# A change to a kernel

A Trainium2 kernel in raw Bass for eight cores. Each change is traced through the code before it is run; then its result is given, and at the end why.

## The inputs

From the reference program:

~~~python
D_MODEL = 1024
BATCH = 8
SEQ = 2048
DEPTH = 1
D_CONF = D_MODEL // 2
D_SC = D_MODEL // 2
GROUP = 128
CONF_KERNEL = 31
SC_KERNEL = 3
N_BRANCH = 2
D_FF = int(math.ceil(8 * D_MODEL / 3 / 256) * 256)
D_IN = 2 * D_CONF + 3 * D_SC + N_BRANCH * D_MODEL
RMS_EPS = 1e-6
LN_EPS = 1e-5
kernel_name = "hybrid_conformer_shortconv_gated_adaln_block"
def setup_inputs(seed: int = 0) -> dict:
    key = jax.random.key(seed)
    ks = jax.random.split(key, 24)
    L, D = DEPTH, D_MODEL
    n = lambda k, shape, s: (jax.random.normal(k, shape, jnp.float32) * s)
    return {
        "x": n(ks[0], (BATCH, SEQ, D), 1.0),
        "c": n(ks[1], (BATCH, D), 1.0),
        "w_ada": n(ks[2], (L, D, 6 * D), 0.3 * D ** -0.5),
        "b_ada": n(ks[3], (L, 6 * D), 0.02),
        "norm1_g": 1.0 + n(ks[4], (L, D), 0.02),
        "w_in": n(ks[5], (L, D, D_IN), D ** -0.5),
        "b_glu": n(ks[6], (L, 2 * D_CONF), 0.02),
        "conf_dw_w": n(ks[7], (L, CONF_KERNEL, D_CONF), CONF_KERNEL ** -0.5),
        "conf_dw_b": n(ks[8], (L, D_CONF), 0.02),
        "conf_ln_g": 1.0 + n(ks[9], (L, D_CONF), 0.02),
        "conf_ln_b": n(ks[10], (L, D_CONF), 0.02),
        "conf_w_out": n(ks[11], (L, D_CONF, D), D_CONF ** -0.5),
        "conf_b_out": n(ks[12], (L, D), 0.02),
        "sc_dw_w": n(ks[13], (L, SC_KERNEL, D_SC), SC_KERNEL ** -0.5),
        "sc_w_out": n(ks[14], (L, D_SC, D), D_SC ** -0.5),
        "b_gate": n(ks[15], (L, N_BRANCH * D), 0.02),
        "w_o": n(ks[16], (L, D, D), D ** -0.5),
        "norm2_g": 1.0 + n(ks[17], (L, D), 0.02),
        "w_gu": n(ks[18], (L, D, 2 * D_FF), D ** -0.5),
        "w_down": n(ks[19], (L, D_FF, D), D_FF ** -0.5),
        "final_g": 1.0 + n(ks[20], (D,), 0.02),
    }
~~~

## The kernel

This version passes the check below. Parts that the changes do not touch are left out, as marked.

~~~python
from contextlib import ExitStack
import numpy as np
import concourse.bass as bass
import concourse.mybir as mybir
from concourse.bass_utils import run_bass_kernel_spmd
F32 = mybir.dt.float32
BF16 = mybir.dt.bfloat16
ALU = mybir.AluOpType
AF = mybir.ActivationFunctionType
ENGS = ("pe", "act", "dve", "pool", "sp")
NCORES = 8
S = 2048
TU = 512
NR = 4
KD = 8
KF = 22
NV = 260
FGROUPS = [(0, 4), (4, 10), (10, 16), (16, 22)]
C_BADA, C_G1, C_BGLU, C_DWB, C_LNG, C_LNB, C_CBO, C_BGATE, C_G2, C_GF, C_DWW, C_SCW, C_EPSR, C_EPSL = (
    0, 48, 56, 64, 68, 72, 76, 84, 100, 108, 116, 244, 256, 257)
class Buf:
    __slots__ = ("name", "w", "r", "lo", "hi", "ov", "excl")
    def __init__(self, name, lo=None, hi=None):
        self.name = name
        self.excl = False
        self.w = None
        self.r = {}
        self.lo = lo
        self.hi = hi
        self.ov = []
class Sched:
    def __init__(self, nc):
        self.nc = nc
        self.ops = {e: [] for e in ENGS}
        self.cnt = {e: 0 for e in ENGS}
        self.known = {e: {} for e in ENGS}
        self.sems = {}
        self.dma_cnt = {}
        self.ibufs = []
    def add_sem(self, key, handle):
        self.sems[key] = handle
    def buf(self, name, lo=None, hi=None):
        b = Buf(name, lo, hi)
        if lo is not None:
            for o in self.ibufs:
                if o.lo < hi and lo < o.hi:
                    o.ov.append(b)
                    b.ov.append(o)
            self.ibufs.append(b)
        return b
    def _need(self, eng, tok):
        if tok is None:
            return
        key, val = tok
        if key == "pe" and eng == "pe":
            return
        if self.known[eng].get(key, 0) >= val:
            return
        self.known[eng][key] = val
        h = self.sems[key]
        self.ops[eng].append(lambda e, h=h, val=val: e.wait_ge(h, val))
# ... lines 62 to 78 left out
    def _mark(self, tok, reads, writes):
        for b in reads:
            if b.r.get(tok[0], 0) < tok[1]:
                b.r[tok[0]] = tok[1]
        for b in writes:
            b.w = tok
            b.r = {}
    def op(self, eng, fn, reads=(), writes=()):
        self.deps(eng, reads, writes)
        self.cnt[eng] += 1
        tok = (eng, self.cnt[eng])
        h = self.sems[eng]
        self.ops[eng].append(lambda e, fn=fn, h=h: fn(e).then_inc(h, 1))
        self._mark(tok, reads, writes)
    def pe_group(self, fns, reads=(), writes=()):
        self.deps("pe", reads, writes)
        self.cnt["pe"] += 1
        tok = ("pe", self.cnt["pe"])
        h = self.sems["pe"]
        for f in fns[:-1]:
            self.ops["pe"].append(lambda e, f=f: f(e))
        self.ops["pe"].append(lambda e, f=fns[-1], h=h: f(e).then_inc(h, 1))
        self._mark(tok, reads, writes)
    def dma(self, eng, semkey, fn, reads=(), writes=()):
        self.deps(eng, reads, writes)
        self.dma_cnt[semkey] = self.dma_cnt.get(semkey, 0) + 16
        tok = (semkey, self.dma_cnt[semkey])
        h = self.sems[semkey]
        self.ops[eng].append(lambda e, fn=fn, h=h: fn(e).then_inc(h, 16))
        self._mark(tok, reads, writes)
        return tok
    def dma_group(self, eng, semkey, fns, reads=(), writes=()):
        self.deps(eng, reads, writes)
        h = self.sems[semkey]
        for fn in fns:
            self.dma_cnt[semkey] = self.dma_cnt.get(semkey, 0) + 16
            self.ops[eng].append(lambda e, fn=fn, h=h: fn(e).then_inc(h, 16))
        tok = (semkey, self.dma_cnt[semkey])
        self._mark(tok, reads, writes)
        return tok
    def wait_tok(self, eng, tok):
        self._need(eng, tok)
    def emit(self):
        with self.nc.Block() as block:
            @block.tensor
            def _(e):
                for f in self.ops["pe"]:
                    f(e)
            @block.scalar
            def _(e):
                for f in self.ops["act"]:
                    f(e)
            @block.vector
            def _(e):
                for f in self.ops["dve"]:
                    f(e)
            @block.gpsimd
            def _(e):
                for f in self.ops["pool"]:
                    f(e)
            @block.sync
            def _(e):
                for f in self.ops["sp"]:
                    f(e)
def build_nc():
    nc = bass.Bass("TRN2", target_bir_lowering=False)
    din = lambda n, s: nc.dram_tensor(n, s, F32, kind="ExternalInput").ap()
    xc_d = din("xc", [NR, 128, KD * TU])
    cb_d = din("cb", [128, 1024])
    wada_d = din("wada", [128, 48 * 1024])
# ... lines 149 to 153 left out
    out_d = nc.dram_tensor("outT", [1024, S], F32, kind="ExternalOutput").ap()
    with ExitStack() as st:
        NARENA = 53200
        arena = st.enter_context(nc.sbuf_tensor("arena", [128, NARENA], F32))
        ps = st.enter_context(nc.psum_tensor("ps", [128, 8 * TU], F32))
        sch = Sched(nc)
        for e in ENGS:
            sch.add_sem(e, st.enter_context(nc.semaphore("s_" + e)))
        def dsem(name):
            sch.add_sem(name, st.enter_context(nc.semaphore(name)))
            return name
        def f32ap(off, n):
            assert off % 4 == 0 and off + 4 * n <= NARENA * 4, (off, n)
            return arena[:, off // 4: off // 4 + n]
        def bfap(off, n):
            assert off % 4 == 0 and n % 2 == 0 and off + 2 * n <= NARENA * 4, (off, n)
            return arena[:, off // 4: off // 4 + n // 2].bitcast(BF16)
        O_XS, O_H, O_VEC, O_CST, O_MOD, O_GM, O_BP = 0, 65536, 98304, 99344, 100176, 100368, 100432
        M = 100480
# ... lines 173 to 180 left out
        B_xs = [[sch.buf("xs%d_%d" % (k, r), O_XS + (r * KD + k) * 2048, O_XS + (r * KD + k + 1) * 2048)
                 for r in range(NR)] for k in range(KD)]
        B_xq = [[sch.buf("xq%d_%d" % (k, q), O_XS + (3 * KD + k) * 2048 + q * 1024, O_XS + (3 * KD + k) * 2048 + q * 1024 + 1024)
                 for q in range(2)] for k in range(KD)]
        B_h = [[sch.buf("h%d_%d" % (k, r), O_H + (k * S + r * TU) * 2, O_H + (k * S + (r + 1) * TU) * 2)
                for r in range(NR)] for k in range(KD)]
        B_vec = sch.buf("vecs", O_VEC, O_VEC + NV * 4)
        B_cst = sch.buf("cst", O_CST, O_CST + 832)
# ... lines 189 to 191 left out
        def mbuf(name, off, nbytes):
            return sch.buf(name, M + off, M + off + nbytes)
        SLOT_OFF = {"A": 0, "B": 8192, "C": 65536, "D": 73728, "CWO": 97536, "SWO": 49280, "E": 49280, "F": 41088}
# ... lines 195 to 197 left out
        def xbuf(name, off, nbytes):
            return sch.buf(name, off, off + nbytes)
        UW, XW = 32 + S, 520
        O_U, O_X, O_ST, O_S = 0, 16640, 33280, 64768
        upad = bfap(O_U, 4 * UW)
        B_upad0 = [xbuf("upad%d" % j, O_U + j * UW * 2, 64) for j in range(4)]
        B_u = [[xbuf("u%d_%d" % (j, r), O_U + (j * UW + 32 + r * TU) * 2, TU * 2) for r in range(NR)] for j in range(4)]
        xsh = bfap(O_X, 16 * XW)
        B_xsh = xbuf("xsh", O_X, 16 * XW * 2)
        stap = bfap(O_ST, 128 * 32)
        B_stap = xbuf("stap", O_ST, 128 * 64)
        sbuf_s = bfap(M + O_S, 4 * S)
        B_s = [[mbuf("s%d_%d" % (j, r), O_S + (j * S + r * TU) * 2, TU * 2) for r in range(NR)] for j in range(4)]
        O_C32, O_CBF, O_CSQ, O_MEAN, O_SQV2, O_RSTD2 = 41472, 49664, 53760, 57856, 59904, 61952
        O_T1, O_SIG = 57472, 97536
# ... lines 213 to 226 left out
        orow = f32ap(O_CSQ, 128)[0:1, :]; B_orow = xbuf("orow", O_CSQ, 512)
        srow = f32ap(O_CBF, TU); B_srow = xbuf("srow", O_CBF, 2048)
        sel = f32ap(M + O_SMALL, 2); B_sel = mbuf("sel", O_SMALL, 8)
        shb = bfap(O_C32, 32 * KD); B_shb = xbuf("shb", O_C32, 64 * KD)
        bgl = f32ap(M + O_SMALL + 32, 8); B_bgl = mbuf("bgl", O_SMALL + 32, 32)
        O_RAW = ([O_H + 7 * 4096 + 2048] + [O_ST + i * 2048 for i in range(4)] + [O_CSQ + i * 2048 for i in range(5)] +
# ... lines 233 to 235 left out
        XST_OFF = [M + 16384, M + 32768, O_X, M + O_S]
        xst = [f32ap(o, KD * TU) for o in XST_OFF]
        B_xst = [[xbuf("xst%d_%d" % (r, k), XST_OFF[r] + k * 2048, 2048) for k in range(KD)] for r in range(NR)]
        sq1 = [bfap(O_C32 + i * 1024, TU) for i in range(8)]; B_sq1 = [xbuf("sq1_%d" % i, O_C32 + i * 1024, 1024) for i in range(8)]
        rs1 = [f32ap(M + O_RS1 + i * 2048, TU) for i in range(2)]; B_rs1 = [mbuf("rs1_%d" % i, O_RS1 + i * 2048, 2048) for i in range(2)]
        class NT:
            pass
        def norm_temps(base, sqbase, tag):
            t = NT()
            sqo = [o + i * 1024 for o in sqbase for i in range(8)]
            t.sq = [bfap(M + o, TU) for o in sqo]
            t.B_sq = [mbuf(tag + "sq%d" % i, o, 1024) for i, o in enumerate(sqo)]
            t.rstd = [f32ap(M + base + i * 2048, TU) for i in range(2)]
            t.B_rstd = [mbuf(tag + "rstd%d" % i, base + i * 2048, 2048) for i in range(2)]
            t.tmp = [f32ap(M + base + 4096 + i * 2048, TU) for i in range(2)]
            t.B_tmp = [mbuf(tag + "tmp%d" % i, base + 4096 + i * 2048, 2048) for i in range(2)]
            return t
        NT_N = norm_temps(94208, (86016, 102400), "n")
        NOT = 8
        ot_i = {"i": 0}
        otile_sem = [dsem("d_ot%d" % i) for i in range(NOT)]
        NT_F = norm_temps(94208, (86016, 102400), "f")
# ... lines 258 to 261 left out
        O_CVP, O_GCS, O_ACC, O_V = 16384, 32896, 36992, 81152
        CW = 2 + S
        cvp = [f32ap(M + O_CVP + i * 8256, CW) for i in range(2)]
        B_cvp0 = [mbuf("cvp0_%d" % i, O_CVP + i * 8256, 8) for i in range(2)]
        B_cvp = [[mbuf("cvp%d_%d" % (i, r), O_CVP + i * 8256 + (2 + r * TU) * 4, TU * 4) for r in range(NR)] for i in range(2)]
        gcs = [f32ap(M + O_GCS + i * 2048, TU) for i in range(2)]; B_gcs = [mbuf("gcs%d" % i, O_GCS + i * 2048, 2048) for i in range(2)]
        acc = [f32ap(M + O_ACC + i * 2048, TU) for i in range(2)]; B_acc = [mbuf("acc%d" % i, O_ACC + i * 2048, 2048) for i in range(2)]
        vbuf = bfap(M + O_V, 4 * S)
        B_v = [[mbuf("v%d_%d" % (j, r), O_V + (j * S + r * TU) * 2, TU * 2) for r in range(NR)] for j in range(4)]
        O_MIX, O_GSB, O_GY = 16384, 57472, 105728
        mixed = bfap(M + O_MIX, KD * S)
        B_mix = [[mbuf("mix%d_%d" % (m, r), O_MIX + (m * S + r * TU) * 2, TU * 2) for r in range(NR)] for m in range(KD)]
        gsb = [f32ap(M + O_GSB + i * 2048, TU) for i in range(2)]; B_gsb = [mbuf("gsb%d" % i, O_GSB + i * 2048, 2048) for i in range(2)]
        gy = [f32ap(M + O_GY + i * 2048, TU) for i in range(2)]; B_gy = [mbuf("gy%d" % i, O_GY + i * 2048, 2048) for i in range(2)]
        O_AB, O_SG = 16384, 81920
        abuf = [bfap(M + O_AB + g * 6 * 4096, 6 * S) for g in range(2)]
        B_ab = [[[mbuf("ab%d_%d_%d" % (g, jj, r), O_AB + g * 24576 + (jj * S + r * TU) * 2, TU * 2) for r in range(NR)]
                 for jj in range(6)] for g in range(2)]
        sg = [f32ap(M + O_SG + i * 2048, TU) for i in range(2)]; B_sg = [mbuf("sg%d" % i, O_SG + i * 2048, 2048) for i in range(2)]
        bank = [ps[:, b * TU:(b + 1) * TU] for b in range(8)]
        B_bank = [sch.buf("bank%d" % b) for b in range(8)]
# ... lines 283 to 285 left out
        def next_bank():
            b = ring["i"] % 6
            ring["i"] += 1
            return b
        def R(r):
            return slice(r * TU, (r + 1) * TU)
        def vcol(c):
            return vecs[:, c:c + 1]
        def ACT(out, in_, func, reads, writes, bias=None, scale=None):
            kw = {}
            if bias is not None:
                kw["bias"] = bias
            if scale is not None:
                kw["scale"] = scale
            sch.op("act", lambda e: e.activation(out=out, in_=in_, func=func, **kw), reads=reads, writes=writes)
        def TT(out, in0, in1, op, reads, writes, eng="dve"):
            sch.op(eng, lambda e: e.tensor_tensor(out=out, in0=in0, in1=in1, op=op), reads=reads, writes=writes)
        def STT(out, in0, scalar, in1, op0, op1, reads, writes, accum_out=None):
            if accum_out is None:
                sch.op("dve", lambda e: e.scalar_tensor_tensor(out=out, in0=in0, scalar=scalar, in1=in1, op0=op0, op1=op1),
                       reads=reads, writes=writes)
            else:
                sch.op("dve", lambda e: e.scalar_tensor_tensor(out=out, in0=in0, scalar=scalar, in1=in1, op0=op0, op1=op1,
                                                               accum_out=accum_out), reads=reads, writes=writes)
        def TS(out, in0, scalar1, op0, reads, writes):
            sch.op("dve", lambda e: e.tensor_scalar(out=out, in0=in0, scalar1=scalar1, scalar2=None, op0=op0),
                   reads=reads, writes=writes)
        def MM(b, pairs, reads):
            fns = []
            n = len(pairs)
            for i, (lt, rh) in enumerate(pairs):
                fns.append(lambda e, lt=lt, rh=rh, i=i: e.matmul(bank[b], lhsT=lt, rhs=rh, start=(i == 0), stop=(i == n - 1)))
            sch.pe_group(fns, reads=reads, writes=[B_bank[b]])
        def load_slot(slot, src, ncols=4096):
            dst = slot_ap[slot][:, 0:ncols]
            return sch.dma("pool", slot_sem[slot], lambda e: e.dma_start(out=dst, in_=src), writes=[slot_buf[slot]])
        s_vec, s_cst, s_cb = dsem("d_vec"), dsem("d_cst"), dsem("d_cb")
        s_x = [[dsem("d_x%d_%d" % (r, q)) for q in range(2)] for r in range(NR)]
        s_w8h = [[dsem("d_w8h%d_%d" % (i, q)) for q in range(2)] for i in range(3)]
        B_slh = [[mbuf("slh%d_%d" % (i, q), SLOT_OFF["ABE"[i]] + q * 4096, 4096) for q in range(2)] for i in range(3)]
        outT3 = out_d.rearrange("(k p) t -> p k t", p=128)
        def load_x(r, q):
            h = 4 * TU
            return sch.dma("sp", s_x[r][q], lambda e: e.dma_start(out=xst[r][:, q * h:(q + 1) * h], in_=xc_d[r][:, q * h:(q + 1) * h]),
                           writes=[B_xst[r][k] for k in range(q * 4, q * 4 + 4)])
        def load_half(i, q):
            dst = slot_ap["ABE"[i]][:, q * 2048:(q + 1) * 2048]
            return sch.dma("pool", s_w8h[i][q], lambda e: e.dma_start(out=dst, in_=w8_d[i][:, q * 2048:(q + 1) * 2048]),
                           writes=[B_slh[i][q]])
        sch.op("dve", lambda e: e.memset(orow, 1.0), writes=[B_orow])
        for u in range(2):
            for hh in range(2):
                sch.op("dve", lambda e, u=u, hh=hh: e.memset(sel[64 * hh:64 * hh + 64, u:u + 1], 1.0 / 32.0 if u == hh else 0.0), writes=[B_sel])
        sch.dma("sp", s_cb, lambda e: e.dma_start(out=crow, in_=cb_d[0:1, :]), writes=[B_crow])
        sch.dma("sp", s_vec, lambda e: e.dma_start(out=vecs, in_=vecs_d), writes=[B_vec])
# ... lines 341 to 343 left out
        def build_stap():
            o3 = stap.rearrange("p (q c) -> p q c", c=32)
            wj = vecs[:, C_DWW:C_DWW + 128]
            i3 = bass.AP(ident32.tensor, ident32.offset, [list(ident32.ap[0]), [0, 128], [1, 32]])
            w3 = bass.AP(wj.tensor, wj.offset, [list(wj.ap[0]), [1, 128], [0, 32]])
            sch.op("dve", lambda e: e.tensor_tensor(out=o3, in0=i3, in1=w3, op=ALU.mult),
                   reads=[B_cst, B_vec], writes=[B_stap])
        s_xsh = dsem("d_xsh")
        def load_xsh(r):
            fns = []
            for i in range(4):
                for p in range(4):
                    c0 = 24 + r * TU - 8 * p
                    dst = xsh[32 * p:32 * p + 32, :].rearrange("p (j c) -> p j c", j=4)[:, :, i * XW:(i + 1) * XW]
                    src = upad[32 * i:32 * i + 32, :].rearrange("p (j c) -> p j c", j=4)[:, :, c0:c0 + XW]
                    fns.append(lambda e, dst=dst, src=src: e.dma_start(out=dst, in_=src))
            return sch.dma_group("sp", s_xsh, fns, reads=[B_u[j][r] for j in range(4)] +
                          [(B_u[j][r - 1] if r > 0 else B_upad0[j]) for j in range(4)], writes=[B_xsh])
        for q in range(2):
            MM(q, [(orow, crow[:, q * 512:(q + 1) * 512])], [B_orow, B_crow])
            ACT(cact[:, q * 512:(q + 1) * 512], bank[q], AF.Silu, [B_bank[q]], [B_cact])
        sch.op("dve", lambda e: e.memset(mod, 0.0), writes=[B_mod])
        STT(bp1, vecs[:, C_BADA + 8:C_BADA + 16], 1.0, vecs[:, C_G1:C_G1 + 8], ALU.add, ALU.mult, [B_vec], [B_bp1])
        def ada_finish(lo, hi):
            TT(mod[:, lo:hi], mod[:, lo:hi], vecs[:, C_BADA + lo:C_BADA + hi], ALU.add, [B_mod, B_vec], [B_mod])
# ... lines 369 to 371 left out
        def crit_load(n):
            i = n % KD
            return sch.dma("sp", wada_sem[i], lambda e: e.dma_start(out=wada[i], in_=wada_d[:, n * 1024:(n + 1) * 1024]), writes=[B_wada[i]])
        def crit_scale(k):
            STT(wada[k], wada[k], 1.0, cact, ALU.mult, ALU.mult, [B_wada[k], B_cact], [B_wada[k], B_sc[k]], accum_out=mod[:, 8 + k:9 + k])
            STT(gm[:, k:k + 1], mod[:, 8 + k:9 + k], vecs[:, C_G1 + k:C_G1 + k + 1], bp1[:, k:k + 1], ALU.mult, ALU.add,
                [B_sc[k], B_bp1, B_vec], [B_gmc[k]])
        def crit_shift(k):
            STT(wada[k], wada[k], 1.0, cact, ALU.mult, ALU.mult, [B_wada[k], B_cact], [B_wada[k], B_sh[k]], accum_out=mod[:, k:k + 1])
            TT(mod[:, k:k + 1], mod[:, k:k + 1], vecs[:, C_BADA + k:C_BADA + k + 1], ALU.add, [B_sh[k], B_vec], [B_sh[k]])
        def in_sq(r, dve=()):
            for k in range(KD):
                xk = xst[r][:, k * TU:(k + 1) * TU]
                if k in dve:
                    TT(sq1[k], xk, xk, ALU.mult, [B_xst[r][k]], [B_sq1[k]])
                else:
                    ACT(sq1[k], xk, AF.Square, [B_xst[r][k]], [B_sq1[k]])
        def in_red(r, b):
            fns = [lambda e, k=k: e.matmul(bank[b], lhsT=ones_d, rhs=sq1[k], start=(k == 0), stop=(k == KD - 1))
                   for k in range(KD)]
            sch.pe_group(fns, reads=list(B_sq1) + [B_cst], writes=[B_bank[b]])
            ACT(rs1[r % 2], bank[b], AF.Ln, [B_bank[b], B_vec], [B_rs1[r % 2]], bias=vcol(C_EPSR))
            ACT(rs1[r % 2], rs1[r % 2], AF.Exp, [B_rs1[r % 2]], [B_rs1[r % 2]], scale=-0.5)
        def in_tmp(r, k):
            xk = xst[r][:, k * TU:(k + 1) * TU]
            TT(xk, xk, rs1[r % 2], ALU.mult, [B_xst[r][k], B_rs1[r % 2]], [B_xst[r][k]])
        def in_hs(r, k):
            out = hbuf[:, k * S + r * TU: k * S + (r + 1) * TU]
            ACT(out, xst[r][:, k * TU:(k + 1) * TU], AF.Copy, [B_xst[r][k], B_gmc[k]], [B_h[k][r]], scale=gm[:, k:k + 1])
        def in_h(r, k, eng):
            xk = xst[r][:, k * TU:(k + 1) * TU]
            out = hbuf[:, k * S + r * TU: k * S + (r + 1) * TU]
            if eng == "act":
                ACT(out, xk, AF.Identity, [B_xst[r][k], B_gmc[k], B_sh[k]], [B_h[k][r]],
                    bias=mod[:, k:k + 1], scale=gm[:, k:k + 1])
            else:
                sch.op(eng, lambda e: e.tensor_scalar(out=out, in0=xk, scalar1=gm[:, k:k + 1], scalar2=mod[:, k:k + 1],
                                                      op0=ALU.mult, op1=ALU.add),
                       reads=[B_xst[r][k], B_gmc[k], B_sh[k]], writes=[B_h[k][r]])
        def xpiece(k, p):
            r, c0, n = p
            return xs[:, (r * KD + k) * TU + c0:(r * KD + k) * TU + c0 + n], (B_xs[k][r] if n == TU else B_xq[k][c0 // 256])
        def norm_apply(p, pi, k, mode, last=False):
# ... lines 415 to 418 left out
            if mode == "final":
# ... lines 420 to 422 left out
                if last and k in (1, 5):
                    TT(ot, xk, rstd, ALU.mult, [B_x, B_rstd], [B_ot[o]], eng="pool")
                    ACT(ot, ot, AF.Copy, [B_ot[o], B_vec], [B_ot[o]], scale=vcol(C_GF + k))
                else:
                    STT(ot, xk, vcol(C_GF + k), rstd, ALU.mult, ALU.mult, [B_x, B_rstd, B_vec], [B_ot[o]])
# ... lines 428 to 441 left out
        def norm_pipe(pieces, order, unit, mode, filler=None, pops=1, lag=2):
            t = NT_F if mode == "final" else NT_N
            G = 4 if mode == "final" else 2
# ... lines 445 to 450 left out
            def slot(m, pi, f32=False):
                s = (pi % 2) * 8 + m
                return (t.sq32 if f32 else t.sq)[s][:, 0:pieces[pi][2]], t.B_sq[s]
            def alone(m, pi):
                return m in ends[pi] and (m == 0 or m - 1 in ends[pi])
            def head(m, pi):
                while m > 0 and m - 1 not in ends[pi]:
                    m -= 1
                return m
            def sq(m, pi):
                xk, B_x = xpiece(m, pieces[pi])
                s, B_s = slot(m, pi, wide and not alone(m, pi))
                ACT(s, xk, AF.Square, [B_x], [B_s])
                if m == 0 or m - 1 in ends[pi]:
                    if m in ends[pi]:
                        reds.append((m, pi))
                else:
                    adds.append((m, pi))
            def add_tiles():
                while adds:
                    m, pi = adds.pop(0)
                    (s0, B0), (s1, B1) = slot(m - 1, pi, wide), slot(m, pi, wide)
                    if m in ends[pi]:
                        o, B_o = slot(head(m, pi), pi) if wide else (s1, B1)
                        TT(o, s0, s1, ALU.add, [B0, B1], [B_o])
                        reds.append((m, pi))
                    else:
                        TT(s1, s0, s1, ALU.add, [B0, B1], [B1])
# ... lines 479 to 482 left out
                nred[pi] += 1
                sch.pe_group([lambda e: e.matmul(bank[b][:, 0:n], lhsT=ones_d, rhs=s, start=first, stop=last)],
                             reads=[B_s, B_cst], writes=[B_bank[b]])
                if last:
                    rs, B_rs = t.rstd[pi % 2][:, 0:n], t.B_rstd[pi % 2]
                    ACT(rs, bank[b][:, 0:n], AF.Ln, [B_bank[b], B_vec], [B_rs], bias=vcol(C_EPSR))
                    ACT(rs, rs, AF.Exp, [B_rs], [B_rs], scale=-0.5)
                    for k in range(KD):
                        tasks.append(lambda k=k: norm_apply(pieces[pi], pi, k, mode, last=(pi == len(pieces) - 1)))
            def pop(n):
                for _ in range(n):
                    if tasks:
                        tasks.pop(0)()
            due = []
            def step(i):
                while due and due[0][0] <= i:
                    red(*due.pop(0)[1])
            def collect(i, d):
                while reds:
                    due.append((i + d, reds.pop(0)))
            i = 0
            for (m, pi) in order:
                unit(m, pieces[pi])
                step(i)
                d = lag if pieces[pi][2] == TU else lag + 1
                add_tiles()
                collect(i, max(1, d - 1) if G > 1 else d)
                sq(m, pi)
                collect(i, d)
                pop(pops)
                i += 1
            if filler is not None:
                state = {"u": 0}
                def after():
                    state["u"] += 1
                    add_tiles()
                    collect(0, 0)
                    if state["u"] == 2:
                        step(10 ** 9)
                    pop(2)
                filler(after)
            add_tiles()
            collect(0, 0)
            step(10 ** 9)
            pop(len(tasks))
        def stages():
            def hk(k, r):
                return hbuf[:, k * S + r * TU: k * S + (r + 1) * TU]
            def w8pairs(slot, blk, r):
                return [(slot_ap[slot][:, kt * 512 + blk * 128: kt * 512 + (blk + 1) * 128], hk(kt, r)) for kt in range(KD)]
            def w8h_unit(i, blk, r):
                c0 = (blk // 2) * 2048 + (blk % 2) * 128
                return ([(slot_ap["ABE"[i]][:, c0 + kt * 256: c0 + kt * 256 + 128], hk(kt, r)) for kt in range(KD)],
                        h_reads(r) + [B_slh[i][blk // 2]])
            def h_reads(r):
                return [B_h[k][r] for k in range(KD)]
            load_x(1, 0)
            load_x(1, 1)
            tok_sc = [crit_load(8 + k) for k in range(KD)]
            tok_sh = [None] * KD
            sch.wait_tok("pool", (s_x[0][0], 16))
            load_half(0, 0)
            load_half(0, 1)
            for jj in range(4):
                sch.op("pool", lambda e, jj=jj: e.memset(upad[:, jj * UW: jj * UW + 32], 0.0), writes=[B_upad0[jj]])
            sch.wait_tok("pool", tok_sc[5])
            load_half(1, 0)
            load_half(1, 1)
            in_sq(0, dve=(1, 3, 5, 7))
            in_red(0, 7)
            for k in range(KD):
                in_tmp(0, k)
            in_sq(1, dve=(5, 7))
            in_red(1, 7)
            lag = {2: (0,), 3: (1, 2), 4: (3, 4), 5: (5,), 6: (6,), 7: (7,)}
            def stream(k, r):
                for blk in range(4):
                    lt = slot_ap["A"][:, k * 512 + blk * 128: k * 512 + (blk + 1) * 128]
                    b = r * 4 + blk
                    sch.pe_group([lambda e, b=b, lt=lt: e.matmul(bank[b], lhsT=lt, rhs=hk(k, r), start=(k == 0), stop=(k == KD - 1))],
                                 reads=[B_h[k][r], B_slh[0][k // 4]], writes=[B_bank[b]])
            for k in range(KD):
                crit_scale(k)
                tok_sh[k] = crit_load(k)
                if k == 1:
                    for kk in range(4):
                        in_tmp(1, kk)
                elif k == 2:
                    for kk in range(4, KD):
                        in_tmp(1, kk)
                in_hs(0, k)
                stream(k, 0)
                for kk in lag.get(k, ()):
                    in_hs(1, kk)
                    stream(kk, 1)
            gl = {"i": 0}
            def raw_out(j, r, q, b):
                n = r * 8 + j * 2 + q
                if n % 4 == 1:
                    sch.op("dve", lambda e: e.tensor_copy(out=raw[n], in_=bank[b]), reads=[B_bank[b]], writes=[B_raw[n]])
                else:
                    ACT(raw[n], bank[b], AF.Copy, [B_bank[b]], [B_raw[n]])
            def u_raw(j, r):
                for q in range(2):
                    b = next_bank()
                    MM(b, *w8h_unit(1, (j % 2) * 2 + q, r))
                    raw_out(j, r, q, b)
            def glu_raw(j, r):
                i = gl["i"] % 2
                gl["i"] += 1
                n = r * 8 + j * 2
                ACT(sig[i], raw[n], AF.Sigmoid, [B_raw[n], B_bgl], [B_sig[i]], bias=bgl[:, 4 + j:5 + j])
                STT(upad[:, j * UW + 32 + r * TU: j * UW + 32 + (r + 1) * TU], raw[n + 1], bgl[:, j:j + 1], sig[i], ALU.add, ALU.mult,
                    [B_raw[n + 1], B_sig[i], B_bgl], [B_u[j][r]])
            def shift_rows():
                w0 = slot_ap["A"].rearrange("p (k c) -> p k c", c=512)
                w1 = slot_ap["B"].rearrange("p (q k c) -> p k q c", q=2, c=256)
                fns = []
                for kk in range(4):
                    for g in range(4):
                        k = (g % 2) * 4 + kk
                        rhs = w0[:, k] if g < 2 else w1[:, k]
                        fns.append(lambda e, g=g, k=k, kk=kk, rhs=rhs: e.matmul(
                            bank[6][32 * g:32 * g + 32, :], lhsT=shb[:, k * 32:(k + 1) * 32], rhs=rhs, start=(kk == 0), stop=(kk == 3)))
                sch.pe_group(fns, reads=[B_shb] + B_slh[0] + B_slh[1], writes=[B_bank[6]])
                ACT(srow, bank[6], AF.Copy, [B_bank[6]], [B_srow])
            def shift_cols():
                sch.pe_group([lambda e, n=n: e.matmul(bank[7][:, 2 * n:2 * n + 2], lhsT=srow[:, n * 128:(n + 1) * 128], rhs=sel,
                                                      start=True, stop=True) for n in range(4)],
                             reads=[B_srow, B_sel], writes=[B_bank[7]])
                cols = bank[7][:, 0:8].rearrange("p (j q u) -> p q u j", q=2, u=2)
                for q, c0 in ((1, 0), (0, 4)):
                    o3, v3 = [a[:, c:c + 4].rearrange("p (u j) -> p u j", u=2) for a, c in ((bgl, c0), (vecs, C_BGLU + c0))]
                    TT(o3, cols[:, q], v3, ALU.add, [B_bank[7], B_vec], [B_bgl])
            crit_shift(0)
            crit_shift(1)
            for r in range(2):
                for blk in range(4):
                    raw_out(blk // 2, r, blk % 2, r * 4 + blk)
            sch.wait_tok("pool", tok_sh[3])
            tok_e = load_half(2, 0)
            load_half(2, 1)
            crit_shift(2)
            crit_shift(3)
            u_raw(2, 0)
            crit_shift(4)
            u_raw(3, 0)
            for k in range(4):
                in_h(0, k, "act")
            crit_shift(5)
            u_raw(2, 1)
            in_h(0, 4, "act")
            in_h(0, 5, "act")
            crit_shift(6)
            in_h(0, 6, "act")
            u_raw(3, 1)
            crit_shift(7)
            m8 = mod[:, 0:KD]
            mrep = bass.AP(m8.tensor, m8.offset, [list(m8.ap[0]), [1, KD], [0, 32]])
            sch.op("dve", lambda e: e.tensor_copy(out=shb.rearrange("p (k c) -> p k c", c=32), in_=mrep), reads=list(B_sh), writes=[B_shb])
            in_h(0, 7, "act")
            for k in range(KD):
                in_h(1, k, ("act", "dve", "act", "act", "dve", "act", "dve", "act")[k])
            load_slot("F", w8_d[3])
            sch.wait_tok("sp", tok_e)
            load_x(2, 0)
            load_x(2, 1)
            sch.wait_tok("sp", (slot_sem["F"], sch.dma_cnt[slot_sem["F"]]))
            load_x(3, 0)
            load_x(3, 1)
            shift_rows()
            def glu(j, r, b1, b2):
                i = gl["i"] % 2
                gl["i"] += 1
                ACT(sig[i], bank[b1], AF.Sigmoid, [B_bank[b1], B_vec], [B_sig[i]], bias=vcol(C_BGLU + 4 + j))
                STT(upad[:, j * UW + 32 + r * TU: j * UW + 32 + (r + 1) * TU], bank[b2], vcol(C_BGLU + j), sig[i], ALU.add, ALU.mult,
                    [B_bank[b2], B_sig[i], B_vec], [B_u[j][r]])
            def u_unit(j, r):
                blk = (j % 2) * 2
                b1 = next_bank()
                b2 = next_bank()
                for (b, bk) in ((b1, blk), (b2, blk + 1)):
                    if j < 2:
                        MM(b, w8pairs("A", bk, r), h_reads(r) + [B_slh[0][0], B_slh[0][1]])
                    else:
                        MM(b, *w8h_unit(1, bk, r))
                glu(j, r, b1, b2)
            def conv_a(r, hook=None):
                for j in range(4):
                    b = next_bank()
                    fns = []
                    for m in range(8):
                        for i in range(4):
                            g = j * 4 + i
                            fns.append(lambda e, b=b, g=g, i=i, m=m: e.matmul(
                                bank[b][32 * i:32 * i + 32, :], lhsT=stap[:, (g * 8 + m) * 32:(g * 8 + m + 1) * 32],
                                rhs=xsh[:, g * XW + 8 - m: g * XW + 8 - m + TU], start=(m == 0), stop=(m == 7)))
                    sch.pe_group(fns, reads=[B_stap, B_xsh], writes=[B_bank[b]])
                    ACT(c32[:, j * TU:(j + 1) * TU], bank[b], AF.Identity, [B_bank[b], B_vec], [B_c32[j]], bias=vcol(C_DWB + j))
                    ACT(csq[:, j * TU:(j + 1) * TU], bank[b], AF.Square, [B_bank[b], B_vec], [B_csq[j]], bias=vcol(C_DWB + j))
                    if j % 2 == 1:
                        TT(cbf[:, j * TU:(j + 1) * TU], c32[:, (j - 1) * TU:j * TU], c32[:, j * TU:(j + 1) * TU], ALU.add,
                           [B_c32[j - 1], B_c32[j]], [B_cbf[j]])
                        TT(csq[:, j * TU:(j + 1) * TU], csq[:, (j - 1) * TU:j * TU], csq[:, j * TU:(j + 1) * TU], ALU.add,
                           [B_csq[j - 1], B_csq[j]], [B_csq[j]])
                    if hook is not None:
                        hook(j)
                if r + 1 < NR:
                    return load_xsh(r + 1)
            pend = []
            def step():
                if pend:
                    pend.pop(0)()
            def flush():
                while pend:
                    step()
            def conv_b(r):
                def st_a():
                    for (bb, src, B_src) in ((6, cbf, B_cbf), (7, csq, B_csq)):
                        MM(bb, [(ones_c, src[:, j * TU:(j + 1) * TU]) for j in (1, 3)], [B_src[1], B_src[3], B_cst])
                    ACT(mean_sb, bank[6], AF.Identity, [B_bank[6]], [B_mean])
                    STT(sqv2, mean_sb, -1.0, mean_sb, ALU.mult, ALU.mult, [B_mean], [B_sqv2])
                    TT(sqv2, bank[7], sqv2, ALU.add, [B_bank[7], B_sqv2], [B_sqv2])
                def st_b():
                    ACT(sqv2, sqv2, AF.Ln, [B_sqv2, B_vec], [B_sqv2], bias=vcol(C_EPSL))
                    ACT(rstd2, sqv2, AF.Exp, [B_sqv2], [B_rstd2], scale=-0.5)
                def st_j(j):
                    i = j % 2
                    TT(t1[i], c32[:, j * TU:(j + 1) * TU], mean_sb, ALU.subtract, [B_c32[j], B_mean], [B_t1[i]])
                    TT(t1[i], t1[i], rstd2, ALU.mult, [B_t1[i], B_rstd2], [B_t1[i]])
                    ACT(sbuf_s[:, j * S + r * TU: j * S + (r + 1) * TU], t1[i], AF.Silu, [B_t1[i], B_vec], [B_s[j][r]],
                        bias=vcol(C_LNB + j), scale=vcol(C_LNG + j))
                pend.append(st_a)
                pend.append(st_b)
                for j in range(4):
                    pend.append(lambda j=j: st_j(j))
            O_BG = 32768
            NRG = 4
            cactG = f32ap(O_BG, 1024); B_cactG = xbuf("cactG", O_BG, 4096)
            junkG = [f32ap(O_BG + 4096 + i * 4096, 1024) for i in range(2)]
            B_junkG = [xbuf("junkG%d" % i, O_BG + 4096 + i * 4096, 4096) for i in range(2)]
            ringG = [f32ap(O_BG + 12288 + i * 4096, 1024) for i in range(NRG)]
            B_ringG = [xbuf("ringG%d" % i, O_BG + 12288 + i * 4096, 4096) for i in range(NRG)]
            ringG_sem = [dsem("d_ringG%d" % i) for i in range(NRG)]
            B_modc = {n: sch.buf("modc%d" % n, O_MOD + n * 4, O_MOD + n * 4 + 4) for n in range(16, 48)}
            s_cG = dsem("d_cactG")
            bg = {"dma": 0, "n": 0}
            def bg_dma():
                c = bg["dma"]
                if c >= 32:
                    return
                bg["dma"] += 1
                i, n = c % NRG, 16 + c
                sch.dma("sp", ringG_sem[i], lambda e: e.dma_start(out=ringG[i], in_=wada_d[:, n * 1024:(n + 1) * 1024]),
                        writes=[B_ringG[i]])
            def bg_init():
                sch.dma("sp", s_cG, lambda e: e.dma_start(out=cactG, in_=cb_d), writes=[B_cactG])
                for _ in range(NRG):
                    bg_dma()
            def bg_step():
                c = bg["n"]
                if c >= 32:
                    return
                bg["n"] += 1
                i, n = c % NRG, 16 + c
                if c == 0:
                    ACT(cactG, cactG, AF.Silu, [B_cactG], [B_cactG])
                STT(junkG[c % 2], ringG[i], 1.0, cactG, ALU.mult, ALU.mult, [B_ringG[i], B_cactG], [B_junkG[c % 2], B_modc[n]],
                    accum_out=mod[:, n:n + 1])
                bg_dma()
                if c == 7:
                    ada_finish(16, 24)
                elif c == 31:
                    ada_finish(24, 48)
                    sch.op("dve", lambda e: e.scalar_tensor_tensor(out=gm[:, 8:16], in0=mod[:, 32:40], scalar=1.0,
                                                                   in1=vecs[:, C_G2:C_G2 + 8], op0=ALU.add, op1=ALU.mult),
                           reads=[B_mod, B_vec], writes=[B_gm])
            sc_slots = ["E", "F", "A"]
            sc = {"i": 0}
            def sc_mm(b, unit, r):
                if unit[0] == "E":
                    MM(b, *w8h_unit(2, unit[1], r))
                else:
                    MM(b, w8pairs(unit[0], unit[1], r), h_reads(r) + [slot_buf[unit[0]]])
            def sc_unit(j, r, hooks=(None, None)):
                if r == 0:
                    sch.op("pool", lambda e, j=j: e.memset(cvp[j % 2][:, 0:2], 0.0), writes=[B_cvp0[j % 2]])
                cv = cvp[j % 2]
                units = []
                for q in range(3):
                    seq = j * 3 + q
                    units.append((sc_slots[seq // 4], seq % 4))
                i = sc["i"] % 2
                sc["i"] += 1
                b = next_bank()
                sc_mm(b, units[0], r)
                ACT(gcs[i], bank[b], AF.Identity, [B_bank[b]], [B_gcs[i]])
                if hooks[0] is not None:
                    hooks[0]()
                b = next_bank()
                sc_mm(b, units[1], r)
                TT(cv[:, 2 + r * TU: 2 + (r + 1) * TU], bank[b], gcs[i], ALU.mult, [B_bank[b], B_gcs[i]], [B_cvp[j % 2][r]])
                rd = [B_cvp[j % 2][r]] + ([B_cvp[j % 2][r - 1]] if r > 0 else [B_cvp0[j % 2]])
                ACT(acc[i], cv[:, r * TU + 2: r * TU + 2 + TU], AF.Identity, rd + [B_vec], [B_acc[i]], scale=vcol(C_SCW + j * 3 + 2))
                step()
                STT(acc[i], cv[:, r * TU + 1: r * TU + 1 + TU], vcol(C_SCW + j * 3 + 1), acc[i], ALU.mult, ALU.add,
                    rd + [B_vec, B_acc[i]], [B_acc[i]])
                STT(acc[i], cv[:, r * TU: r * TU + TU], vcol(C_SCW + j * 3), acc[i], ALU.mult, ALU.add,
                    rd + [B_vec, B_acc[i]], [B_acc[i]])
                if hooks[1] is not None:
                    hooks[1]()
                b = next_bank()
                sc_mm(b, units[2], r)
                TT(vbuf[:, j * S + r * TU: j * S + (r + 1) * TU], bank[b], acc[i], ALU.mult, [B_bank[b], B_acc[i]], [B_v[j][r]])
                step()
            def in_apply(r, ks=range(KD)):
                for k in ks:
                    in_tmp(r, k)
                    in_h(r, k, "pool" if k in (1, 4) else "act")
            sc_unit(0, 0, (shift_cols, None))
            glu_raw(0, 0)
            sc_unit(0, 1)
            in_sq(2, dve=(7,))
            glu_raw(1, 0)
            def hook2():
                in_red(2, 6)
                in_apply(2)
            sc_unit(1, 0, (None, hook2))
            glu_raw(2, 0)
            glu_raw(3, 0)
            sc_unit(1, 1)
            for j in range(4):
                glu_raw(j, 1)
            load_xsh(0)
            build_stap()
            u_unit(0, 2)
            in_sq(3)
            u_unit(1, 2)
            u_unit(2, 2)
            in_red(3, 7)
            in_apply(3)
            u_unit(3, 2)
            conv_a(0)
            conv_b(0)
            for j in range(4):
                u_unit(j, 3)
                step()
                if j == 1:
                    load_slot("A", w8_d[4])
            load_slot("B", w8_d[5])
            flush()
            sc_unit(0, 2)
            sc_unit(0, 3)
            conv_a(1)
            conv_b(1)
            sc_unit(1, 2)
            sc_unit(1, 3)
            load_slot("SWO", w4_d[1])
            sc_unit(2, 0)
            flush()
            conv_a(2)
            conv_b(2)
            for r in range(1, NR):
                sc_unit(2, r)
            flush()
            load_slot("CWO", w4_d[0])
            conv_a(3)
            conv_b(3)
            for r in range(NR):
                sc_unit(3, r)
            flush()
            bg_init()
            load_slot("A", w8_d[6])
            def reload_x(r):
                sch.dma("sp", s_xr[r], lambda e: e.dma_start(out=xs[:, r * 4096:(r + 1) * 4096], in_=xc_d[r]),
                        writes=[B_xs[k][r] for k in range(KD)])
            gate_slots = ["B", "A", "B", "A"]
            for m in range(KD):
                gi = m // 2
                slot = gate_slots[gi]
                blkA, blkB = (m % 2) * 2, (m % 2) * 2 + 1
                for r in range(NR):
                    b = next_bank()
                    MM(b, w8pairs(slot, blkA, r), h_reads(r) + [slot_buf[slot]])
                    ACT(gsb[0], bank[b], AF.Sigmoid, [B_bank[b], B_vec], [B_gsb[0]], bias=vcol(C_BGATE + m))
                    b = next_bank()
                    MM(b, [(slot_ap["CWO"][:, kt * 1024 + m * 128: kt * 1024 + (m + 1) * 128], sbuf_s[:, kt * S + r * TU: kt * S + (r + 1) * TU])
                           for kt in range(4)], [B_s[kt][r] for kt in range(4)] + [slot_buf["CWO"]])
                    i = r % 2
                    STT(gy[i], bank[b], vcol(C_CBO + m), gsb[0], ALU.add, ALU.mult, [B_bank[b], B_gsb[0], B_vec], [B_gy[i]])
                    b = next_bank()
                    MM(b, w8pairs(slot, blkB, r), h_reads(r) + [slot_buf[slot]])
                    ACT(gsb[1], bank[b], AF.Sigmoid, [B_bank[b], B_vec], [B_gsb[1]], bias=vcol(C_BGATE + 8 + m))
                    b = next_bank()
                    MM(b, [(slot_ap["SWO"][:, kt * 1024 + m * 128: kt * 1024 + (m + 1) * 128], vbuf[:, kt * S + r * TU: kt * S + (r + 1) * TU])
                           for kt in range(4)], [B_v[kt][r] for kt in range(4)] + [slot_buf["SWO"]])
                    TT(gsb[1], bank[b], gsb[1], ALU.mult, [B_bank[b], B_gsb[1]], [B_gsb[1]])
                    TT(mixed[:, m * S + r * TU: m * S + (r + 1) * TU], gsb[1], gy[i], ALU.add, [B_gsb[1], B_gy[i]], [B_mix[m][r]])
                    if m > 0 or r > 0:
                        bg_step()
                    if m == KD - 1 and r == 0:
                        bg_step()
                if m in (1, 2):
                    reload_x(m - 1)
                if m == 1:
                    load_slot("B", w8_d[7])
                if m == 3:
                    load_slot("A", w8_d[8])
                if m == 5:
                    load_slot("B", w8_d[9])
            assert bg["n"] == 32
            reload_x(2)
            reload_x(3)
            load_slot("A", w8_d[10])
            load_slot("C", w8_d[11])
            load_slot("D", w8_d[12])
            def wo_unit(m, p):
                r = p[0]
                slot = "B" if m < 4 else "A"
                b = next_bank()
                MM(b, [(slot_ap[slot][:, kt * 512 + (m % 4) * 128: kt * 512 + (m % 4 + 1) * 128],
                        mixed[:, kt * S + r * TU: kt * S + (r + 1) * TU]) for kt in range(KD)],
                   [B_mix[kt][r] for kt in range(KD)] + [slot_buf[slot]])
                xk, B_x = xpiece(m, p)
                STT(xk, bank[b], mod[:, 16 + m:17 + m], xk, ALU.mult, ALU.add, [B_bank[b], B_mod, B_x], [B_x])
            ffn_slots = ["C", "D", "B", "A"]
            fs = {"i": 0, "next_gu": 13, "next_wd": 0}
            gu_slot = {}
            gu_done = set()
            fcnt = {"i": 0}
            def gu_unit(g, j, r):
                j0, j1 = FGROUPS[g]
                q = j // 2
                if q not in gu_slot:
                    slot = ffn_slots[fs["i"] % 4]
                    fs["i"] += 1
                    if q >= 2:
                        load_slot(slot, w8_d[11 + q])
                    gu_slot[q] = slot
                slot = gu_slot[q]
                blk = (j % 2) * 2
                i = fcnt["i"] % 2
                fcnt["i"] += 1
                b = next_bank()
                MM(b, w8pairs(slot, blk, r), h_reads(r) + [slot_buf[slot]])
                ACT(sg[i], bank[b], AF.Silu, [B_bank[b]], [B_sg[i]])
                b = next_bank()
                MM(b, w8pairs(slot, blk + 1, r), h_reads(r) + [slot_buf[slot]])
                jj = j - j0
                TT(abuf[g % 2][:, jj * S + r * TU: jj * S + (r + 1) * TU], bank[b], sg[i], ALU.mult,
                   [B_bank[b], B_sg[i]], [B_ab[g % 2][jj][r]])
                gu_done.add((j, r))
            def fill(after):
                for (j, rr) in [(0, 0), (1, 0), (0, 1), (1, 1), (2, 0), (3, 0), (2, 1), (3, 1), (0, 2), (1, 2)]:
                    gu_unit(0, j, rr)
                    after()
            full = [(r, 0, TU) for r in range(NR)]
            wo_order = ([(m, 0) for m in range(4)] + [(m, 1) for m in range(4)] + [(m, 0) for m in range(4, KD)] +
                        [(m, 1) for m in range(4, KD)] + [(m, r) for r in (2, 3) for m in range(KD)])
            norm_pipe(full, wo_order, wo_unit, 2, filler=fill)
            def gu_stage(g):
                j0, j1 = FGROUPS[g]
                if g == 0:
                    order = [(j, r) for r in range(NR) for j in (0, 1)] + [(j, r) for j in range(2, j1) for r in range(NR)]
                else:
                    order = [(j, r) for j in range(j0, j1) for r in range(NR)]
                for (j, r) in order:
                    if (j, r) not in gu_done:
                        gu_unit(g, j, r)
            def wd_slot(g, half):
                slot = ffn_slots[fs["i"] % 4]
                fs["i"] += 1
                load_slot(slot, wd_d[g * 2 + half], ncols=3072)
                return slot
# ... lines 957 to 972 left out
            def down_stage(g):
                parts = [(g, [wd_slot(g, 0), wd_slot(g, 1)])]
                for m in range(KD):
                    for r in range(NR):
                        down_unit(parts, m, (r, 0, TU))
            def down_last():
                s = [wd_slot(g, half) for half in range(2) for g in (2, 3)]
                parts = [(2, [s[0], s[2]]), (3, [s[1], s[3]])]
                pieces = [(r, 0, TU) for r in range(NR - 1)] + [(NR - 1, 0, 256), (NR - 1, 256, 256)]
                norm_pipe(pieces, [(m, pi) for pi in range(len(pieces)) for m in range(KD)],
                          lambda m, p: down_unit(parts, m, p), "final", lag=2)
# ... lines 984 to 989 left out
            down_last()
        s_xr = [dsem("d_xr%d" % r) for r in range(NR)]
        stages()
        for i in range(NOT):
# ... lines 994 to 997 left out
def _chunk(v):
    return np.ascontiguousarray(np.asarray(v, np.float32).reshape(-1, 128).T)
def _unit(W, col_starts, kpad=None):
    KT = W.shape[0] // 128
    Wr = W.reshape(KT, 128, W.shape[1])
    U = np.concatenate([Wr[:, :, c:c + 128] for c in col_starts], axis=2)
    U = U.transpose(1, 0, 2)
    if kpad is not None and kpad > KT:
        U = np.concatenate([U, np.zeros((128, kpad - KT, U.shape[2]), np.float32)], axis=1)
    return np.ascontiguousarray(U).reshape(128, -1)
_NC_CACHE = {}
def _prep(x, c, w_ada, b_ada, norm1_g, w_in, b_glu, conf_dw_w, conf_dw_b, conf_ln_g, conf_ln_b, conf_w_out,
# ... lines 1010 to 1032 left out
    cst[:, 0:32] = np.tile(np.eye(32, dtype=np.float32), (4, 1))
# ... lines 1034 to 1067 left out
    for b in (range(NCORES) if cores is None else cores):
        in_maps.append({
            "xc": np.ascontiguousarray(x[b].reshape(NR, TU, KD, 128).transpose(0, 3, 2, 1)).reshape(NR, 128, KD * TU),
            "cb": np.ascontiguousarray(np.broadcast_to(c[b][None, :], (128, 1024))),
            "wada": wada, "vecs": vecs, "cst": cst, "w8": w8, "w4": w4, "wd": wd,
        })
    return in_maps
def kernel(**inputs):
    in_maps = _prep(**inputs)
    if "nc" not in _NC_CACHE:
        _NC_CACHE["nc"] = build_nc()
    nc = _NC_CACHE["nc"]
    res = run_bass_kernel_spmd(nc, in_maps, core_ids=list(range(NCORES)))
    out = np.stack([np.ascontiguousarray(res.results[b]["outT"].T) for b in range(NCORES)], axis=0)
    return out.astype(np.float32)
~~~

## The check

Each version is built for the chip and then run in the instruction-level simulator with its race detector on. The run must end, and the outputs must be finite and agree with the reference within bounds. A version can fail by a data race, a semaphore race, a deadlock, NaN or inf, wrong values, a read of memory that it has not written, or a refusal by the build. The simulator fills memory that was never written with NaN and refuses most reads of bytes that still belong to an earlier tile.

## Change 1, to the kernel above

~~~diff
--- before.py
+++ after.py
@@ -605,7 +605,7 @@
                         fns.append(lambda e, g=g, k=k, kk=kk, rhs=rhs: e.matmul(
                             bank[6][32 * g:32 * g + 32, :], lhsT=shb[:, k * 32:(k + 1) * 32], rhs=rhs, start=(kk == 0), stop=(kk == 3)))
                 sch.pe_group(fns, reads=[B_shb] + B_slh[0] + B_slh[1], writes=[B_bank[6]])
-                ACT(srow, bank[6], AF.Copy, [B_bank[6]], [B_srow])
+                sch.op("dve", lambda e: e.tensor_copy(out=srow, in_=bank[6]), reads=[B_bank[6]], writes=[B_srow])
             def shift_cols():
                 sch.pe_group([lambda e, n=n: e.matmul(bank[7][:, 2 * n:2 * n + 2], lhsT=srow[:, n * 128:(n + 1) * 128], rhs=sel,
                                                       start=True, stop=True) for n in range(4)],
@@ -640,6 +640,7 @@
             m8 = mod[:, 0:KD]
             mrep = bass.AP(m8.tensor, m8.offset, [list(m8.ap[0]), [1, KD], [0, 32]])
             sch.op("dve", lambda e: e.tensor_copy(out=shb.rearrange("p (k c) -> p k c", c=32), in_=mrep), reads=list(B_sh), writes=[B_shb])
+            shift_rows()
             in_h(0, 7, "act")
             for k in range(KD):
                 in_h(1, k, ("act", "dve", "act", "act", "dve", "act", "dve", "act")[k])
@@ -650,7 +651,6 @@
             sch.wait_tok("sp", (slot_sem["F"], sch.dma_cnt[slot_sem["F"]]))
             load_x(3, 0)
             load_x(3, 1)
-            shift_rows()
             def glu(j, r, b1, b2):
                 i = gl["i"] % 2
                 gl["i"] += 1
@@ -687,8 +687,8 @@
                            [B_csq[j - 1], B_csq[j]], [B_csq[j]])
                     if hook is not None:
                         hook(j)
-                if r + 1 < NR:
-                    return load_xsh(r + 1)
+                if 0 < r < NR - 1:
+                    load_xsh(r + 1)
             pend = []
             def step():
                 if pend:
@@ -802,7 +802,7 @@
             sc_unit(0, 0, (shift_cols, None))
             glu_raw(0, 0)
             sc_unit(0, 1)
-            in_sq(2, dve=(7,))
+            in_sq(2, dve=(3, 7))
             glu_raw(1, 0)
             def hook2():
                 in_red(2, 6)
@@ -811,12 +811,11 @@
             glu_raw(2, 0)
             glu_raw(3, 0)
             sc_unit(1, 1)
-            for j in range(4):
-                glu_raw(j, 1)
+            glu_raw(0, 1)
             load_xsh(0)
             build_stap()
             u_unit(0, 2)
-            in_sq(3)
+            in_sq(3, dve=(1, 3, 5, 7))
             u_unit(1, 2)
             u_unit(2, 2)
             in_red(3, 7)
@@ -826,6 +825,10 @@
             conv_b(0)
             for j in range(4):
                 u_unit(j, 3)
+                if j < 3:
+                    glu_raw(j + 1, 1)
+                if j == 2:
+                    load_xsh(1)
                 step()
                 if j == 1:
                     load_slot("A", w8_d[4])
~~~

### Trace

1. The hunks, in order.
 - `shift_rows`: the copy of bank 6 into `srow` moves from ScalarE to VectorE `tensor_copy`.
 - The call `shift_rows()` moves up, directly behind the write of `shb` and ahead of `in_h(0, 7)`, `in_h(1, *)`, the load of slot F and `load_x(2/3)`.
 - `conv_a`: `load_xsh(r + 1)` now runs only for r = 1 and 2.
 - `in_sq(2)`: k = 3 moves to VectorE.
 - `glu_raw(1..3, 1)` leave their place before `load_xsh(0)`; `in_sq(3)` puts k = 1, 3, 5, 7 on VectorE.
 - In the `u_unit(j, 3)` loop: `glu_raw(j + 1, 1)` for j < 3, and `load_xsh(1)` at j = 2. Buffers: `raw[10..15]`, `sig`, `u1_1..u3_1`, `xsh`, semaphore `d_xsh`.

2. The VectorE copy. `srow = f32ap(O_CBF, TU)` is fp32 in SBUF, 128 by 512, and bank 6 is fp32 PSUM. VectorE may read PSUM and write SBUF, and there is one tensor input. All four quadrants of bank 6 are written, by g = 0..3 at partitions 32g. The operation is registered with `reads=[B_bank[6]]` and `writes=[B_srow]`, so its semaphore is `s_dve`, and `shift_cols` takes its wait from `B_srow`. The operand and the bookkeeping are legal.

3. Can the earlier `shift_rows` read something not yet made? It reads `shb`, `B_slh[0]` and `B_slh[1]`. The copy into `shb` is the operation just above. `load_half(0, *)` and `load_half(1, *)` were issued before the streams. The function is defined before `crit_shift(0)`, so the name exists.

4. Is bank 6 free there? `stream(k, 1)` with blk = 2 used bank 1*4+2 = 6, and the drain loop calls `raw_out(1, 1, 0, 6)` before this point. `u_raw` takes `next_bank()`, which is modulo 6. `B_bank[6]` carries that drain as a reader, and the group writes `B_bank[6]`. The next user is `in_red(2, 6)` in `hook2`, which writes the same Buf after the VectorE copy. Bank order holds by these registrations.

5. Does writing `srow` earlier damage a live tensor? Its bytes are 49664 to 51712. Crossed by the move are `in_h` (xst[0] and xst[1] at M+16384 and M+32768, h r = 0 and 1), slot F (M+41088) and `load_x(2/3)` (16640 to 33024 and M+64768 to M+81152). None touches that range. All `raw_out` calls, ending with `u_raw(3, 1)`, precede both positions, so the order of `srow` against the raw writes is unchanged.

6. Could the new VectorE order make a cycle? VectorE does the `shb` copy, then waits for the PE group, then goes on to `in_h(1, 1, "dve")`. PE waits for the `shb` copy, which is earlier on VectorE. Each wait is taken from a token already registered in program order, so a cycle would need a token from a later operation, and `_need` is only given stored ones.

7. `in_sq(2, dve=(3, 7))` and `in_sq(3, dve=(1, 3, 5, 7))`. The call is `TT(sq1[k], xk, xk, ALU.mult, ...)`, the form already used for r = 0. Both inputs are the same AP, so both start at partition 0. Each k writes `B_sq1[k]`, and `in_red` reads the whole list. The producing engine alone changes.

8. Does each shifted tile still get loaded once, before its convolution? `load_xsh(0)` stands before `conv_a(0)`. `conv_a(0)` loads nothing now. `load_xsh(1)` comes at j = 2, before `conv_a(1)`. `conv_a(1)` loads 2, `conv_a(2)` loads 3, `conv_a(3)` none. Each group has 16 DMAs, so `d_xsh` ends at 256, 512, 768 and 1024, as before.

9. Does `load_xsh(1)` see complete inputs? For p = 0, c0 = 24 + 512 = 536 and the end is 1056; for p = 3, c0 = 512 and the end is 1032. Columns 32 to 544 are r = 0, 544 to 1056 are r = 1. `u0_1` comes from `glu_raw(0, 1)`, and `u1_1..u3_1` from j = 0, 1, 2, each ahead of the load in that iteration. The reads name `B_u[j][1]` and `B_u[j][0]`. The write of `B_xsh` follows `conv_a(0)`, whose PE groups are its registered readers; those groups waited for `d_xsh` to reach 256, so the two groups on one semaphore do not overlap. Between the two groups that avoids what the Trainium skill's DMA page warns against, two in-flight DMAs sharing a semaphore; within a group the 16 DMAs do share `d_xsh`, and each wait is for the group's full count.

10. Does `load_xsh(0)` need r = 1? With c0 = 24 its end is 544, exactly the end of r = 0. It does not.

11. Do the raw tiles live long enough? `raw[8]` and `raw[9]` sit at `O_CSQ` + 6144 and + 8192, that is 59904 and 61952, the bytes of `sqv2` and `rstd2`. They are consumed by the retained `glu_raw(0, 1)`, before `st_a`. `raw[1..4]` at `O_ST` are consumed by the r = 0 calls before `build_stap`. `raw[5..7]` in the csq and mean range are consumed there too.

12. `raw[10..15]` now live across `load_xsh(0)` (16640 to 33280), the stap write (33280 to 41472), `u_unit(*, 2)`, `u0_3` to `u2_3` progressively, h r = 3, `conv_a(0)` (c32, cbf, csq) and, for the later ones, `st_a` and `st_b`. Their offsets are in the omitted continuation of `O_RAW`. An overlap with any of these would replace the values in an ordered way and give wrong numbers. The printed list shows no such overlap: its last printed entries cover only through `raw[9]`. The interleave places `glu_raw(3, 1)` ahead of `st_j(0)`, so writes of `t1` come after all raw reads. This remains open.

13. `bgl` at `O_SMALL` + 32 is written by `shift_cols` and still holds for the later reads; no printed write in the span touches it. `sig[i]` alternates by `gl["i"]`, with `B_sig[i]` tracking each reuse, and each ACT and STT pair uses one i.

14. Weighing. No certain fault appears in the printed lines. The riskiest new access is the late read of `raw[10..15]`, partly unprovable because of the omitted offsets; should it fail, the mode would be wrong values. For `load_xsh(1)`, the closing line is `reads=[B_u[j][r] for j in range(4)]` behind `glu_raw(j + 1, 1)`. The forecast is a pass, with that reservation.

Verdict before the run: it passes the check (chance of passing: 69 in 100).

### Result

The version passed the check.

## Why change 1 passed

A near version read memory that it had not written, or went out of bounds:

~~~text
RuntimeError: Attempt to read data for sbuf tensor arena (id: 6) accessed memory that's partially uninitialized
~~~

From that version to this one:

~~~diff
--- before.py
+++ after.py
@@ -688,6 +688,6 @@
                     if hook is not None:
                         hook(j)
-                if r + 1 < NR:
-                    return load_xsh(r + 1)
+                if 0 < r < NR - 1:
+                    load_xsh(r + 1)
             pend = []
             def step():
@@ -828,4 +828,6 @@
                 if j < 3:
                     glu_raw(j + 1, 1)
+                if j == 2:
+                    load_xsh(1)
                 step()
                 if j == 1:
~~~

The delicate spot is the second shifted load. The change moves `glu_raw(1..3, 1)` from before `load_xsh(0)` into the `u_unit(j, 3)` loop, so `u1_1`, `u2_1` and `u3_1` are written only after `conv_a(0)`. `load_xsh(1)` copies `upad` columns from 536 to 1056 for p = 0 and from 512 to 1032 for p = 3, and columns 544 to 1056 of each row j are the r = 1 tile. The code decides: `_need` waits only on tokens already registered when the load is traced, so a load placed before its producer gets no wait for it.

Two edits keep the order. `if 0 < r < NR - 1:` stops `conv_a(0)` from issuing the load, and `load_xsh(1)` at j = 2 follows `glu_raw(3, 1)`, the last of the three writers.

The near version kept `if r + 1 < NR:` and had no load in the loop, so `conv_a(0)` issued `load_xsh(1)` before any of those three `glu_raw` calls. The message, "accessed memory that's partially uninitialized" on `arena`, fits: row 0 had been written by `glu_raw(0, 1)`, while rows 1 to 3 had not. It names no instruction, but the two versions differ only in where `load_xsh(1)` is issued, so the fault comes with that early load. In the kernel before the change, all four `glu_raw(j, 1)` stood ahead of `load_xsh(0)`.

On a chip. No chip run of this version is shown, and a pass in the simulator leaves that open.

The trace in hindsight. The forecast was right. Steps 8 and 9 decided it: `conv_a(0)` loads nothing now, and `load_xsh(1)` is issued after `u1_1` to `u3_1`. Recounted: 536 to 1056, 512 to 1032, and 16 DMAs of 16 making 256 per group. Step 12 rested on left-out lines, the offsets of `raw[10..15]`; its list also leaves out `load_slot("A", w8_d[4])`, issued at j = 1 while `raw[14]` and `raw[15]` still wait for `glu_raw(3, 1)`. The pass settles that doubt for the simulated run: no overwrite there spoiled the output beyond the bounds. Step 14 names those raw reads as the riskiest access, though the near version broke at the load that it names second.

To carry over. When producers of a DMA's source are moved later, check that every load reading those columns is traced after the last of them, including loads issued inside another function, since this scheduler waits only on tokens already registered.
